# A change to a kernel

A Trainium2 kernel in Tile for eight cores. Each change is traced through the code before it is run; then its result is given, and at the end why.

## The inputs

From the reference program:

~~~python
D_MODEL = 1024
BATCH = 1
SEQ = 512
DEPTH = 1
CHUNK = 64
EPS = 1e-6
GMLP_BLOCK = 128
GMLP_GROUPS = 4
GMLP_GROUP_DIM = 128
GMLP_WIDTH = GMLP_GROUPS * GMLP_GROUP_DIM
HG_HEADS = 8
HG_DK = 128
HG_DV = D_MODEL // HG_HEADS
HG_WIDTH = HG_HEADS * HG_DK
HG_VWIDTH = HG_HEADS * HG_DV
N_BRANCH = 2
D_FF = 4 * D_MODEL
IN_SPLITS = (GMLP_WIDTH, GMLP_WIDTH, HG_WIDTH, HG_WIDTH, HG_VWIDTH, HG_VWIDTH, D_MODEL, D_MODEL)
IN_COLS = sum(IN_SPLITS)
kernel_name = "hybrid_gmlp_hgrn2_gated_trunk"
_drawn_inputs = setup_float32
def setup_float32(seed: int = 0) -> dict:
    key = jax.random.key(0)
    ks = jax.random.split(key, 16)
    n = jax.random.normal
    f32 = jnp.float32
    return {
        "x": n(ks[0], (BATCH, SEQ, D_MODEL), f32),
        "w_in": n(ks[1], (DEPTH, D_MODEL, IN_COLS), f32) * D_MODEL ** -0.5,
        "gmlp_ln_g": 1.0 + 0.05 * n(ks[2], (DEPTH, GMLP_WIDTH), f32),
        "gmlp_ln_b": 0.02 * n(ks[3], (DEPTH, GMLP_WIDTH), f32),
        "gmlp_ws": n(ks[4], (DEPTH, GMLP_GROUPS, GMLP_BLOCK, GMLP_BLOCK), f32) * GMLP_BLOCK ** -0.5,
        "gmlp_bs": 1.0 + 0.05 * n(ks[5], (DEPTH, GMLP_GROUPS, GMLP_BLOCK), f32),
        "w_up_a": n(ks[6], (DEPTH, GMLP_WIDTH, D_MODEL), f32) * GMLP_WIDTH ** -0.5,
        "hg_lb": 0.5 * n(ks[7], (DEPTH, HG_WIDTH), f32),
        "hg_norm_g": 1.0 + 0.05 * n(ks[8], (DEPTH, HG_DV), f32),
        "w_up_b": n(ks[9], (DEPTH, HG_VWIDTH, D_MODEL), f32) * HG_VWIDTH ** -0.5,
        "w_out": n(ks[10], (DEPTH, D_MODEL, D_MODEL), f32) * D_MODEL ** -0.5,
        "norm_mix": 1.0 + 0.05 * n(ks[11], (DEPTH, D_MODEL), f32),
        "norm_ffn": 1.0 + 0.05 * n(ks[12], (DEPTH, D_MODEL), f32),
        "w_ff1": n(ks[13], (DEPTH, D_MODEL, D_FF), f32) * D_MODEL ** -0.5,
        "w_ff2": n(ks[14], (DEPTH, D_FF, D_MODEL), f32) * (0.5 * D_FF ** -0.5),
        "final_norm": 1.0 + 0.05 * n(ks[15], (D_MODEL,), f32),
    }
def setup_float32(seed=0):
    import zlib
    import numpy as np
    out = dict(_drawn_inputs(seed))
    spreads = {}
    factors = {'gmlp_ln_g': 4.155,
     'gmlp_ln_b': 22.903,
     'gmlp_bs': 3.518,
     'hg_norm_g': 3.74,
     'norm_ffn': 3.98}
    for name, (base, spread) in spreads.items():
        noise = np.random.default_rng([zlib.crc32(name.encode()), seed]).standard_normal(out[name].shape)
        drawn = base * np.exp(spread * noise) if base else spread * noise
        out[name] = __import__('jax').numpy.asarray(drawn.astype(out[name].dtype))
    for name, factor in factors.items():
        out[name] = (out[name] * factor).astype(out[name].dtype)
    return out
def setup_inputs():
    return {k: jnp.asarray(v).astype(jnp.bfloat16) for k, v in setup_float32(0).items()}
~~~

## The kernel

This version passes the check below. Lines that stand in the diff are not repeated here, as marked.

~~~python
import numpy as np
import ml_dtypes
from concourse import mybir
import concourse.bass as bass
BF = mybir.dt.bfloat16
F32 = mybir.dt.float32
AF = mybir.ActivationFunctionType
AL = mybir.AluOpType
ALL = ("core_a", "core_b", "hbm")
EPS = 1e-6
def input_shard_spec():
    return {
        "w_ff1": (None, None, ALL),
        "w_ff2": (None, ALL, None),
        "gmlp_ws": (None, ("core_a", "core_b"), None, None),
        "gmlp_bs": (None, ("core_a", "core_b"), None),
        "gmlp_ln_g": (None, ALL),
        "gmlp_ln_b": (None, ALL),
    }
# ... lines 20 to 34 stand in the diff
    G8 = [list(range(8))]
    cb_np, cf_np = _consts()
    cb_d = nc.inline_tensor(cb_np, name="constb")
    cf_d = nc.inline_tensor(cf_np, name="constf")
    win = ins["w_in"][0].rearrange("(k p) c -> p k c", p=128)
    xin = ins["x"][0]
    PE, DVE, ACT, POOL = (mybir.EngineType.PE, mybir.EngineType.DVE, mybir.EngineType.Activation,
                          mybir.EngineType.Pool)
    def after(inst, other):
        tc.add_manual_dep(inst.ins, other.ins.name,
                          mybir.DependencyInfo(mybir.DependencyClass.Sync, mybir.DependencyReason.DATA),
                          reason="paced load")
    sb = tc.sbuf_pool(name="sb", bufs=1)
    pool = sb.__enter__()
    T = lambda shape, dt, name: pool.tile(shape, dt, name=name)
# ... lines 50 to 56 stand in the diff
    wf = T([128, 8, 128], BF, "wf")
    nc.sync.dma_start(out=wf[:], in_=win[:, :, bass.ds(pid * 128 + 2048, 128)])
    wq = T([128, 8, 128], BF, "wq")
    nc.sync.dma_start(out=wq[:], in_=win[:, :, bass.ds(pid * 128 + 1024, 128)])
    wuv = T([128, 8, 128], BF, "wuv")
    nc.sync.dma_start(out=wuv[:, :, 0:64], in_=win[:, :, bass.ds(pid * 64, 64)])
    nc.sync.dma_start(out=wuv[:, :, 64:128], in_=win[:, :, bass.ds(pid * 64 + 512, 64)])
    wi = T([128, 8, 128], BF, "wi")
    nc.sync.dma_start(out=wi[:], in_=win[:, :, bass.ds(pid * 128 + 3072, 128)])
    ws = T([128, 128], BF, "ws")
    lnr = T([1, 128], BF, "lnr")
    wo_ = T([128, 8, 128], BF, "wo_")
    nc.sync.dma_start(out=wo_[:], in_=win[:, :, bass.ds(pid * 128 + 4096, 128)])
    wg = T([128, 8, 256], BF, "wg")
    lg = nc.sync.dma_start(out=wg[:], in_=win[:, :, bass.ds(pid * 256 + 5120, 256)])
    fin = T([1, 1024], BF, "fin")
    cf = T([128, 256], F32, "cf")
    xo = T([64, 1024], BF, "xo")
    big = []
    def load(out, in_):
        i = nc.sync.dma_start(out=out, in_=in_)
        if len(big) >= 2:
            after(i, big[-2])
        big.append(i)
        return i
    load(xo[:], xin[bass.ds(pid * 64, 64), :])
    wua = T([128, 4, 1024], BF, "wua")
    uav = ins["w_up_a"][0].rearrange("(p a) m -> p a m", a=4)
    for i in range(2):
        load(wua[:, 2 * i:2 * i + 2, :], uav[:, 2 * i:2 * i + 2, :])
    wub = T([128, 8, 1024], BF, "wub")
    for i in range(4):
# ... lines 89 to 109 stand in the diff
    gr = T([128, 8, 2, 64], BF, "gr")
    gm = T([64, 8, 64], BF, "gm")
    gmr = T([128, 4, 64], BF, "gmr")
    ob = T([128, 8, 64], BF, "ob")
# ... lines 114 to 123 stand in the diff
    mh = T([128, 4], F32, "mh")
    nc.vector.memset(mh[:], -0.5)
    ones1 = T([1, 128], BF, "ones1")
# ... lines 127 to 138 stand in the diff
        junk = T([128, 2, 1024], BF, "junk")
        xs = T([128, 4, 1024], BF, "xs")
        hT = T([128, 8, 512], BF, "hT")
        vec = T([128, 18], F32, "vec")
        vmix = T([128, 8], F32, "vmix")
        def sq_act(j, c0, c1):
            nc.scalar.activation(junk[:, 0, c0:c1], x[:, j, c0:c1], AF.Square, accum_out=ssx[:, j, 0:1])
        def sq_dve(j, c0, c1, o):
            nc.vector.scalar_tensor_tensor(junk[:, 1, c0:c1], x[:, j, c0:c1], 1.0, x[:, j, c0:c1], AL.mult, AL.mult,
                                           accum_out=ssx[:, j, o:o + 1])
        def rstd(j, both):
            if both:
                nc.vector.scalar_tensor_tensor(rsx[:, j:j + 1], ssx[:, j, 0:1], 1024 * EPS, ssx[:, j, 1:2],
                                               AL.add, AL.add)
            else:
                nc.vector.tensor_scalar(rsx[:, j:j + 1], ssx[:, j, 0:1], 1024 * EPS, None, AL.add)
            nc.gpsimd.tensor_tensor(rsx[:, j:j + 1], rsx[:, j:j + 1], mh[:, 0:1], op=AL.pow)
        def scale(j):
            nc.vector.tensor_scalar(xs[:, j, :], x[:, j, :], rsx[:, j:j + 1], None, AL.mult)
        sig1 = T([1, 1], F32, "sig1")
        with tc.manual_schedule(engines={PE, DVE, ACT, POOL}):
            nc.scalar.activation(sig1[:], mh[0:1, 0:1], AF.Sigmoid)
            nc.gpsimd.dma_start(out=vecs[0:8, :], in_=ins["norm_mix"][0].rearrange("(k p) -> k p", p=128))
            nc.gpsimd.dma_start(out=vecs[8:16, :], in_=ins["norm_ffn"][0].rearrange("(k p) -> k p", p=128))
            nc.gpsimd.dma_start(out=vecs[16:17, :], in_=ins["hg_norm_g"][:, :])
            nc.gpsimd.dma_start(out=vecs[17:18, :], in_=ins["gmlp_bs"][0])
# ... lines 165 to 191 stand in the diff
                            j = 2 * h + jj
                            nc.tensor.transpose(tp[:, kk, 128 * jj:128 * jj + 128], xs[:, j, 128 * k:128 * k + 128],
                                                identb)
                    for kk in range(4):
                        k = 4 * k4 + kk
                        dst = hT[:, k, 256 * h:256 * h + 256]
                        if k4 == 0:
                            nc.scalar.activation(dst, tp[:, kk, :], AF.Copy, scale=vmix[:, k:k + 1])
                        else:
                            nc.vector.tensor_scalar(dst, tp[:, kk, :], vmix[:, k:k + 1], None, AL.mult)
            nc.gpsimd.dma_start(out=ws[:], in_=ins["gmlp_ws"][0, 0])
            nc.gpsimd.dma_start(out=lnr[:, 0:64], in_=ins["gmlp_ln_g"][:, :])
            nc.gpsimd.dma_start(out=lnr[:, 64:128], in_=ins["gmlp_ln_b"][:, :])
            nc.gpsimd.dma_start(out=fin[:], in_=ins["final_norm"][:].unsqueeze(0))
            nc.gpsimd.dma_start(out=cf[:], in_=cf_d[:, :])
        def proj_col(w, c0, name):
            p = ps.tile([128, 512], F32, name=name, tag="mm", bufs=3)
# ... lines 209 to 230 stand in the diff
            t2 = T([128, n], F32, f"tot{b}")
# ... lines 232 to 237 stand in the diff
            nc.vector.tensor_tensor(q0[:, sl], pq[:, sl], sq[:, sl], op=AL.mult)
            nc.vector.tensor_tensor(Pq[:, sl], q0[:, sl], f[:, sl], op=AL.mult)
        SA = ps.tile([128, 3, 4, 32], F32, name="SA", tag="sc", bufs=3)
        SB = ps.tile([128, 3, 4, 32], F32, name="SB", tag="sc", bufs=3)
        MM = T([128, 6, 4, 32], BF, "MM")
        def small(S, l, Q, h):
            for i in range(8 * h, 8 * h + 8):
                j, r = divmod(i, 4)
                nc.tensor.matmul(S[32 * r:32 * r + 32, l, j, :], Pk[:, 32 * i:32 * i + 32], Q[:, 32 * i:32 * i + 32],
                                 start=True, stop=True)
        def update(b, h):
            n = 256 // (2 * b)
            sl = slice(256 * h, 256 * h + 256)
# ... lines 251 to 264 stand in the diff
            for h in range(2):
# ... lines 266 to 271 stand in the diff
                j, h = divmod(m, 2)
# ... lines 273 to 315 stand in the diff
        nc.scalar.copy(wsT[:], wsp[:])
        nc.gpsimd.memset(wsT[64:128, 0:64], 0.0)
        lnp = ps.tile([128, 128], F32, name="lnp", tag="tp", bufs=2)
        nc.tensor.matmul(lnp[:], ones1[:], lnr[:], start=True, stop=True)
        lnb = T([128, 128], F32, "lnb")
        nc.scalar.copy(lnb[:], lnp[:])
        mv = T([128, 4, 2], F32, "mv")
        for j in range(4):
            nc.vector.bn_aggr(mv[:, j, :], sta[:, :, 6 * j:6 * j + 6])
        rl = T([128, 4], F32, "rl")
        nc.vector.tensor_scalar(rl[:], mv[:, :, 1], 4 * EPS, None, AL.add)
        nc.gpsimd.tensor_tensor(rl[:], rl[:], mh[:], op=AL.pow)
        vn = T([128, 4, 64], F32, "vn")
        vh = T([128, 4, 64], BF, "vh")
        for j in range(4):
            nc.vector.tensor_scalar(vn[:, j, :], g2[:, j, 64:128], mv[:, j, 0:1], rl[:, j:j + 1], AL.subtract, AL.mult)
        nc.vector.tensor_tensor(vn[:], vn[:], lnb[:, 0:64].unsqueeze(1).broadcast_to([128, 4, 64]), op=AL.mult)
        nc.vector.tensor_tensor(vh[:], vn[:], lnb[:, 64:128].unsqueeze(1).broadcast_to([128, 4, 64]), op=AL.add)
        pm = ps.tile([128, 4, 64], F32, name="pm", tag="tp", bufs=2)
        nc.tensor.matmul(pm[:], wsT[:], vh[:], start=True, stop=True)
        gmx = T([128, 4, 64], BF, "gmx")
        nc.vector.scalar_tensor_tensor(gmx[:], pm[:], vec[:, 17:18], g2[:, :, 0:64], AL.add, AL.mult)
        pgt = ps.tile([64, 512], BF, name="pgt", tag="tp", bufs=2)
        for j in range(4):
# ... lines 340 to 439 stand in the diff
            for i in range(4):
# ... lines 441 to 487 stand in the diff
~~~

## The check

Each version is built for the chip and then run in the instruction-level simulator with its race detector on. The run must end, and the outputs must be finite and agree with the reference within bounds. A version can fail by a data race, a semaphore race, a deadlock, NaN or inf, wrong values, a read of memory that it has not written, or a refusal by the build. The simulator fills memory that was never written with NaN and refuses most reads of bytes that still belong to an earlier tile. Tile gives a tile its slot at its first write; tiles of one tag take their slots in the order in which the code first writes them, while other ready work may be reordered; a deadlock over slots is found when the kernel is built. The race detector takes semaphore waits and drains, with what follows from them, as order. Queue order serves between TensorE's matmuls and transposes, except in the row-tile case below; on another engine it does not order a compute instruction's write after an earlier compute instruction's read, whatever the distance. It also counts as data races, when nothing orders them, two engines on one PSUM bank and 32-partition quadrant, reads included; two matmuls from different row tiles of one tiling mode into one bank and quadrant; and two Pool instructions in which different Q7 cores both read or both write the same 16 partitions, the cores being counted from each operand's start partition. A wait on an engine's compute instruction covers its earlier compute instructions. Most reads of SBUF or PSUM bytes last written under another tensor's name are refused, padding included.

## Change 1, to the kernel above

~~~diff
--- before.py
+++ after.py
@@ -20,15 +20,17 @@
 def _consts():
     p = np.arange(128)
     ident = np.eye(128, dtype=np.float32)
-    pair = (p[:, None] % 64 == p[None, :] % 64).astype(np.float32)
+    quad = (p[:, None] % 32 == p[None, :] % 32).astype(np.float32)
     s = np.arange(32)[:, None]
     t = np.arange(32)[None, :]
     ms = [(s == t)]
     for b in (1, 2, 4, 8, 16):
         ms.append((s // (2 * b) == t // (2 * b)) & (s % (2 * b) < b) & (t % (2 * b) >= b))
     masks = np.tile(np.concatenate([m.astype(np.float32) for m in ms], axis=1), (4, 1))
-    cb = np.concatenate([ident, masks], axis=1).astype(ml_dtypes.bfloat16)
-    cf = np.concatenate([ident, pair], axis=1)
+    c = np.arange(32)
+    sel = [(p[:, None] % 16 + 16 * i == c[None, :]).astype(np.float32) for i in range(2)]
+    cb = np.concatenate([ident, masks] + sel, axis=1).astype(ml_dtypes.bfloat16)
+    cf = np.concatenate([ident, quad], axis=1)
     return cb, cf
 def kernel(tc, ins, outs):
     nc = tc.nc
@@ -50,7 +52,7 @@
     x = T([128, 4, 1024], BF, "x")
     for j in range(4):
         nc.sync.dma_start(out=x[:, j, :], in_=xin[128 * j:128 * j + 128, :])
-    cb = T([128, 128 + 192], BF, "cb")
+    cb = T([128, 128 + 192 + 64], BF, "cb")
     nc.sync.dma_start(out=cb[:], in_=cb_d[:, :])
     pid = nc.sync.partition_id()
     vecs = T([18, 128], BF, "vecs")
@@ -89,21 +91,22 @@
         load(wub[:, 2 * i:2 * i + 2, :],
              ins["w_up_b"][0, 256 * i:256 * i + 256, :].rearrange("(k p) c -> p k c", p=128))
     wout = T([128, 8, 1024], BF, "wout")
-    wout_loads = [load(wout[:, 2 * i:2 * i + 2, :],
-                       ins["w_out"][0, 256 * i:256 * i + 256, :].rearrange("(k p) c -> p k c", p=128))
-                  for i in range(4)]
+    lwo = [load(wout[:, 2 * i:2 * i + 2, :],
+                ins["w_out"][0, 256 * i:256 * i + 256, :].rearrange("(k p) c -> p k c", p=128))
+           for i in range(4)]
     wf1 = T([128, 8, 512], BF, "wf1")
     for i in range(2):
         load(wf1[:, 4 * i:4 * i + 4, :],
              ins["w_ff1"][0, 512 * i:512 * i + 512, :].rearrange("(k p) c -> p k c", p=128))
     wf2 = T([128, 4, 1024], BF, "wf2")
-    wf2_loads = [load(wf2[:, 2 * i:2 * i + 2, :],
-                      ins["w_ff2"][0, 256 * i:256 * i + 256, :].rearrange("(k p) c -> p k c", p=128))
-                 for i in range(2)]
+    lw2 = [load(wf2[:, 2 * i:2 * i + 2, :],
+                ins["w_ff2"][0, 256 * i:256 * i + 256, :].rearrange("(k p) c -> p k c", p=128))
+           for i in range(2)]
     identb = cb[:, 0:128]
     masks = cb[:, 128:320].rearrange("p (l t) -> p l t", l=6)
     identf = cf[:, 0:128]
-    pairf = cf[:, 128:256]
+    quadf = cf[:, 128:256]
+    sel = [cb[:, 320:352], cb[:, 352:384]]
     st = T([128, 24], F32, "st")
     sta = T([128, 8, 24], F32, "sta")
     gt = T([128, 2, 8, 64], BF, "gt")
@@ -114,10 +117,10 @@
     obr = T([128, 8, 64], BF, "obr")
     xs2 = [T([128, 4, 64], BF, f"xs2_{i}") for i in range(2)]
     xr2 = [T([128, 8, 4, 64], BF, f"xr2_{i}") for i in range(2)]
-    f2s = [T([128, 8, 256], BF, f"f2s_{i}") for i in range(2)]
-    f2r = [T([128, 8, 256], BF, f"f2r_{i}") for i in range(2)]
-    fo = T([128, 512], BF, "fo")
-    fr = T([128, 8, 512], BF, "fr")
+    f2s = [T([128, 1024], BF, f"f2s_{i}") for i in range(4)]
+    f2r = [T([128, 1024], BF, f"f2r_{i}") for i in range(4)]
+    fo = [T([128, 256], BF, f"fo_{i}") for i in range(2)]
+    fr = [T([128, 8, 256], BF, f"fr_{i}") for i in range(2)]
     SC = T([128, 4, 512], BF, "SC")
     warm = T([128, 512], BF, "warm")
     nc.vector.memset(warm[:], 0.0)
@@ -127,12 +130,13 @@
     nc.vector.memset(ones1[:], 1.0)
     scd = SC[:].rearrange("p a (c t) -> p (a c) t", t=128)[:, 0:16:5, :]
     nc.vector.memset(scd, 0.0)
-    ccm = tc.collective(replica_groups=G8, sems=9,
-                        shared_outs=[t[:] for t in (sta, gr, gmr, obr, xr2[0], xr2[1], f2r[0], f2r[1], fr)])
+    ccm = tc.collective(replica_groups=G8, sems=12,
+                        shared_outs=[t[:] for t in (sta, gr, gmr, obr, *xr2, *f2r, *fr)])
     cc = ccm.__enter__()
     def send(i, dst, src, **kw):
         inc = cc.remote_dma_broadcast_einops(dst[:], src[:], remote_sem=cc.sems[i], **kw)
         cc.wait_inc(cc.sems[i], inc, acquire=[dst[:]])
+        return cc.last_trigger
     with tc.psum_pool(name="psA", bufs=1) as ps:
         ssx = T([128, 4, 2], F32, "ssx")
         rsx = T([128, 4], F32, "rsx")
@@ -165,27 +169,27 @@
             wp = ps.tile([128, 512], F32, name="wp", tag="mm", bufs=3)
             for i in range(22):
                 nc.tensor.matmul(wp[:], warm[:, 0:128], warm[:], start=True, stop=True)
-            sq_dve(0, 0, 1024, 0)
+            sq_act(0, 0, 1024)
+            sq_dve(1, 512, 1024, 1)
             rstd(0, False)
-            sq_act(1, 0, 1024)
-            rstd(1, False)
+            sq_act(1, 0, 512)
+            rstd(1, True)
             scale(0)
-            sq_act(2, 0, 512)
-            sq_dve(2, 512, 1024, 1)
-            rstd(2, True)
+            sq_act(2, 0, 1024)
             scale(1)
-            sq_act(3, 0, 512)
-            sq_dve(3, 512, 1024, 1)
+            rstd(2, False)
+            sq_dve(3, 640, 1024, 1)
+            sq_act(3, 0, 640)
             rstd(3, True)
             vp = ps.tile([128, 18], BF, name="vp", tag="sc", bufs=3)
             nc.tensor.transpose(vp[:], vecs[:], identb[0:18, 0:18])
+            scale(2)
             nc.vector.tensor_copy(vec[:], vp[:])
             nc.vector.tensor_scalar(vmix[:], vec[:, 0:8], 32.0, None, AL.mult)
-            scale(2)
             scale(3)
             for h in range(2):
                 for k4 in range(2):
-                    tp = ps.tile([128, 4, 256], BF, name="tp", tag="tp", bufs=2)
+                    tp = ps.tile([128, 4, 256], BF, name="tp", tag="tp" if h == 0 else "mm", bufs=3 if h else 2)
                     for kk in range(4):
                         k = 4 * k4 + kk
                         for jj in range(2):
@@ -209,22 +213,50 @@
             for k in range(8):
                 nc.tensor.matmul(p[:], w[:, k, c0:c0 + 128], hT[:, k, :], start=(k == 0), stop=(k == 7))
             return p
-        def proj_row(w, name):
-            p = ps.tile([128, 4, 128], F32, name=name, tag="mm", bufs=3)
+        fills = []
+        done = {}
+        def queue_rows(w, name, post):
+            box = {}
+            def mm(j, k):
+                if not box:
+                    box[0] = ps.tile([128, 4, 128], F32, name=name, tag="mm", bufs=3)
+                nc.tensor.matmul(box[0][:, j, :], hT[:, k, 128 * j:128 * j + 128], w[:, k, :],
+                                 start=(k == 0), stop=(k == 7))
+                if j == 3 and k == 7:
+                    post(box[0])
             for j in range(4):
                 for k in range(8):
-                    nc.tensor.matmul(p[:, j, :], hT[:, k, 128 * j:128 * j + 128], w[:, k, :],
-                                     start=(k == 0), stop=(k == 7))
-            return p
+                    fills.append((mm, j, k))
+        def fill(n):
+            for _ in range(min(n, len(fills))):
+                mm, j, k = fills.pop(0)
+                mm(j, k)
+        er = T([128, 4, 128], F32, "er")
+        g2 = T([128, 4, 128], F32, "g2")
+        def post_uv(puv):
+            nc.scalar.activation(er[:], puv[:], AF.Erf, scale=0.7071067811865476)
+            nc.vector.scalar_tensor_tensor(g2[:], er[:], 1.0, puv[:], AL.add, AL.mult)
+            for j in range(4):
+                nc.vector.bn_stats(st[:, 6 * j:6 * j + 6], g2[:, j, 64:128])
+            send(0, sta, st, repeat="R p f -> S p R f")
+        V = T([128, 4, 128], BF, "V")
+        def post_i(pi):
+            nc.scalar.copy(V[:], pi[:])
+        so = T([128, 4, 128], F32, "so")
+        szo = T([128, 4, 128], BF, "szo")
+        def post_o(po_):
+            nc.scalar.activation(so[:], po_[:], AF.Sigmoid)
+            nc.vector.tensor_tensor(szo[:], po_[:], so[:], op=AL.mult)
+        queue_rows(wuv, "puv", post_uv)
+        queue_rows(wi, "pi", post_i)
+        queue_rows(wo_, "po_", post_o)
+        ms = tc.manual_schedule(engines={PE})
+        ms.__enter__()
         pf = proj_col(wf, 0, "pf")
         f = T([128, 512], F32, "f")
         Pk = T([128, 512], BF, "Pk")
         nc.scalar.activation(f[:], pf[:], AF.Sigmoid)
         nc.scalar.activation(Pk[:], pf[:], AF.Sigmoid, scale=-1.0)
-        pq = proj_col(wq, 0, "pq")
-        sq = T([128, 512], F32, "sq")
-        q0 = T([128, 512], BF, "q0")
-        Pq = T([128, 512], BF, "Pq")
         tots = [f]
         for b in (1, 2, 4, 8, 16, 32, 64):
             n = 512 // (2 * b)
@@ -232,6 +264,10 @@
             tv = tots[-1][:].rearrange("p (n h) -> p n h", h=2)
             nc.vector.tensor_tensor(t2[:], tv[:, :, 0], tv[:, :, 1], op=AL.mult)
             tots.append(t2)
+        pq = proj_col(wq, 0, "pq")
+        sq = T([128, 512], F32, "sq")
+        q0 = T([128, 512], BF, "q0")
+        Pq = T([128, 512], BF, "Pq")
         for h in range(2):
             sl = slice(256 * h, 256 * h + 256)
             nc.scalar.activation(sq[:, sl], pq[:, sl], AF.Sigmoid)
@@ -251,14 +287,15 @@
             tv = tots[b.bit_length() - 1][:].rearrange("p (n h) -> p n h", h=2)[:, n * h:n * h + n]
             q4 = Pq[:, sl].rearrange("p (n h b) -> p n h b", h=2, b=b)
             k4 = Pk[:, sl].rearrange("p (n h b) -> p n h b", h=2, b=b)
-            nc.vector.tensor_tensor(q4[:, :, 1, :], q4[:, :, 1, :], tv[:, :, 0:1].broadcast_to([128, n, b]), op=AL.mult)
-            if b == 64:
+            if b == 64 and h == 1:
                 for i in range(2):
                     nc.scalar.activation(k4[:, i, 0, :], k4[:, i, 0, :], AF.Copy, scale=tv[:, i, 1:2])
-                return
-            eng = nc.vector if h == 0 else nc.gpsimd
-            eng.tensor_tensor(k4[:, :, 0, :], k4[:, :, 0, :], tv[:, :, 1:2].broadcast_to([128, n, b]), op=AL.mult)
+            else:
+                eng = nc.gpsimd if h == 1 else nc.vector
+                eng.tensor_tensor(k4[:, :, 0, :], k4[:, :, 0, :], tv[:, :, 1:2].broadcast_to([128, n, b]), op=AL.mult)
+            nc.vector.tensor_tensor(q4[:, :, 1, :], q4[:, :, 1, :], tv[:, :, 0:1].broadcast_to([128, n, b]), op=AL.mult)
         mb = masks.unsqueeze(2).broadcast_to([128, 6, 4, 32])
+        fill(18)
         for h in range(2):
             small(SA, 0, q0, h)
         for l, b in enumerate((1, 2, 4, 8, 16)):
@@ -266,6 +303,9 @@
                 S, li = (SA, l + 1) if l < 2 else (SB, l - 2)
                 small(S, li, Pq, h)
                 update(b, h)
+                fill(5)
+            if l == 2:
+                nc.vector.tensor_tensor(MM[:, 0:3], SA[:], mb[:, 0:3], op=AL.mult)
         O1 = ps.tile([128, 4, 128], F32, name="O1", tag="sc", bufs=3)
         for h2 in range(2):
             for m in range(4 * h2, 4 * h2 + 4):
@@ -273,43 +313,79 @@
                 nc.tensor.matmul(O1[64 * h:64 * h + 32, j, 64 * h + 32:64 * h + 64], Pk[:, 64 * m:64 * m + 32],
                                  Pq[:, 64 * m + 32:64 * m + 64], start=True, stop=True)
             update(32, h2)
-        nc.vector.tensor_tensor(MM[:, 0:3], SA[:], mb[:, 0:3], op=AL.mult)
+            fill(4)
         nc.vector.tensor_tensor(MM[:, 3:6], SB[:], mb[:, 3:6], op=AL.mult)
-        M3 = ps.tile([128, 4, 32], F32, name="M3", tag="tp", bufs=2)
-        for l in range(6):
-            nc.tensor.matmul(M3[:], identb, MM[:, l], start=(l == 0), stop=(l == 5))
-        for r in range(4):
-            nc.scalar.copy(scd[32 * r:32 * r + 32, :, 32 * r:32 * r + 32], M3[32 * r:32 * r + 32])
         O1b = ps.tile([128, 4, 64], F32, name="O1b", tag="sc", bufs=3)
         for h2 in range(2):
             for j in range(2 * h2, 2 * h2 + 2):
                 nc.tensor.matmul(O1b[0:64, j, :], Pk[:, 128 * j:128 * j + 64], Pq[:, 128 * j + 64:128 * j + 128],
                                  start=True, stop=True)
             update(64, h2)
+            fill(4)
+        M3 = ps.tile([128, 4, 32], F32, name="M3", tag="tp", bufs=2)
+        for l in range(6):
+            nc.tensor.matmul(M3[:], identb, MM[:, l], start=(l == 0), stop=(l == 5))
+        O3 = ps.tile([128, 2, 128], F32, name="O3", tag="sc", bufs=3)
+        for p2 in range(2):
+            nc.tensor.matmul(O3[:, p2, :], Pk[:, 256 * p2:256 * p2 + 128], Pq[:, 256 * p2 + 128:256 * p2 + 256],
+                             start=True, stop=True)
+        nc.vector.tensor_scalar(Pk[:, 0:128], Pk[:, 0:128], tots[7][:, 1:2], None, AL.mult)
+        nc.vector.tensor_scalar(Pq[:, 384:512], Pq[:, 384:512], tots[7][:, 2:3], None, AL.mult)
+        for r in range(4):
+            nc.scalar.copy(scd[32 * r:32 * r + 32, :, 32 * r:32 * r + 32], M3[32 * r:32 * r + 32])
         for h in range(2):
             dst = scd[64 * h:64 * h + 32, :, 64 * h + 32:64 * h + 64]
             nc.scalar.copy(dst, O1[64 * h:64 * h + 32, :, 64 * h + 32:64 * h + 64])
         nc.scalar.copy(scd[0:64, :, 64:128], O1b[0:64])
-        O3 = ps.tile([128, 2, 128], F32, name="O3", tag="sc", bufs=3)
-        for p2 in range(2):
-            nc.tensor.matmul(O3[:, p2, :], Pk[:, 256 * p2:256 * p2 + 128], Pq[:, 256 * p2 + 128:256 * p2 + 256],
-                             start=True, stop=True)
-        nc.scalar.activation(Pk[:, 0:128], Pk[:, 0:128], AF.Copy, scale=tots[7][:, 1:2])
-        nc.vector.tensor_scalar(Pq[:, 384:512], Pq[:, 384:512], tots[7][:, 2:3], None, AL.mult)
         nc.scalar.copy(SC[:, 0, 128:256], O3[:, 0, :])
-        nc.scalar.copy(SC[:, 2, 384:512], O3[:, 1, :])
+        fill(4)
         O2 = ps.tile([128, 2, 256], F32, name="O2", tag="sc", bufs=3)
         for s2 in range(2):
             nc.tensor.matmul(O2[:, s2, :], Pk[:, 128 * s2:128 * s2 + 128], Pq[:, 256:512], start=True, stop=True)
-        nc.scalar.copy(SC[:, 0:2, 256:512], O2[:])
-        puv = proj_row(wuv, "puv")
-        er = T([128, 4, 128], F32, "er")
-        nc.scalar.activation(er[:], puv[:], AF.Erf, scale=0.7071067811865476)
-        g2 = T([128, 4, 128], F32, "g2")
-        nc.vector.scalar_tensor_tensor(g2[:], er[:], 1.0, puv[:], AL.add, AL.mult)
-        for j in range(4):
-            nc.vector.bn_stats(st[:, 6 * j:6 * j + 6], g2[:, j, 64:128])
-        send(0, sta, st, repeat="R p f -> S p R f")
+        nc.vector.tensor_copy(SC[:, 2, 384:512], O3[:, 1, :])
+        nc.scalar.copy(SC[:, 0, 256:512], O2[:, 0])
+        nc.vector.tensor_copy(SC[:, 1, 256:512], O2[:, 1])
+        fill(96)
+        po = ps.tile([128, 4, 128], F32, name="po", tag="mm", bufs=3)
+        oss = T([128, 4], F32, "oss")
+        ors = T([128, 4], F32, "ors")
+        jo = T([128, 4, 128], BF, "jo")
+        on = T([128, 4, 128], BF, "on")
+        pot = ps.tile([128, 512], BF, name="pot", tag="tp", bufs=2)
+        def o_half(h):
+            for j in range(2 * h, 2 * h + 2):
+                for s in range(j + 1):
+                    nc.tensor.matmul(po[:, j, :], SC[:, s, 128 * j:128 * j + 128], V[:, s, :],
+                                     start=(s == 0), stop=(s == j))
+            sl = slice(2 * h, 2 * h + 2)
+            for j in range(2 * h, 2 * h + 2):
+                nc.scalar.activation(jo[:, j, :], po[:, j, :], AF.Square, accum_out=oss[:, j:j + 1])
+            nc.vector.tensor_scalar(ors[:, sl], oss[:, sl], 1.0 / 128, EPS, AL.mult, AL.add)
+            nc.gpsimd.tensor_tensor(ors[:, sl], ors[:, sl], mh[:, sl], op=AL.pow)
+            for j in range(2 * h, 2 * h + 2):
+                nc.vector.scalar_tensor_tensor(on[:, j, :], po[:, j, :], ors[:, j:j + 1], szo[:, j, :],
+                                               AL.mult, AL.mult)
+        def o_tr(h):
+            for j in range(2 * h, 2 * h + 2):
+                nc.tensor.transpose(pot[:, 128 * j:128 * j + 128], on[:, j, :], identb)
+            nc.vector.tensor_scalar(ob[:, 4 * h:4 * h + 4].rearrange("p s f -> p (s f)"),
+                                    pot[:, 256 * h:256 * h + 256], vec[:, 16:17], None, AL.mult)
+        o_half(0)
+        o_half(1)
+        pg0 = ps.tile([128, 512], F32, name="pg0", tag="mm", bufs=3)
+        pg1 = ps.tile([128, 512], F32, name="pg1", tag="mm", bufs=3)
+        def gate(p, i, k0, k1):
+            for k in range(k0, k1):
+                nc.tensor.matmul(p[:], wg[:, k, 128 * i:128 * i + 128], hT[:, k, :], start=(k == 0), stop=(k == 7))
+        gate(pg0, 0, 0, 3)
+        o_tr(0)
+        gate(pg0, 0, 3, 6)
+        o_tr(1)
+        trig_o = send(3, obr, ob, rearrange="R p S f -> S p R f")
+        gate(pg0, 0, 6, 8)
+        gate(pg1, 1, 0, 8)
+        for i, pg in enumerate((pg0, pg1)):
+            nc.scalar.activation(gt[:, i].rearrange("p s f -> p (s f)"), pg[:], AF.Sigmoid)
         wsp = ps.tile([128, 128], BF, name="wsp", tag="tp", bufs=2)
         nc.tensor.transpose(wsp[:], ws[:], identb)
         wsT = T([128, 128], BF, "wsT")
@@ -340,100 +416,84 @@
             nc.tensor.transpose(pgt[:, 128 * j:128 * j + 128], gmx[:, j, :], identb)
         nc.scalar.activation(gm[:].rearrange("p s f -> p (s f)"), pgt[:], AF.Copy, scale=0.5)
         send(2, gmr, gm, rearrange="R (b a) S f -> S (R b) a f", sizes=dict(a=4, b=16))
-        pi = proj_row(wi, "pi")
-        V = T([128, 4, 128], BF, "V")
-        nc.scalar.copy(V[:], pi[:])
-        po_ = proj_row(wo_, "po_")
-        so = T([128, 4, 128], F32, "so")
-        nc.scalar.activation(so[:], po_[:], AF.Sigmoid)
-        szo = T([128, 4, 128], BF, "szo")
-        nc.vector.tensor_tensor(szo[:], po_[:], so[:], op=AL.mult)
-        po = ps.tile([128, 4, 128], F32, name="po", tag="mm", bufs=3)
-        oss = T([128, 4], F32, "oss")
-        ors = T([128, 4], F32, "ors")
-        jo = T([128, 4, 128], BF, "jo")
-        on = T([128, 4, 128], BF, "on")
-        pot = ps.tile([128, 512], BF, name="pot", tag="tp", bufs=2)
-        for h in range(2):
-            for j in range(2 * h, 2 * h + 2):
-                for s in range(j + 1):
-                    nc.tensor.matmul(po[:, j, :], SC[:, s, 128 * j:128 * j + 128], V[:, s, :],
-                                     start=(s == 0), stop=(s == j))
-            sl = slice(2 * h, 2 * h + 2)
-            for j in range(2 * h, 2 * h + 2):
-                nc.scalar.activation(jo[:, j, :], po[:, j, :], AF.Square, accum_out=oss[:, j:j + 1])
-            nc.vector.tensor_scalar(ors[:, sl], oss[:, sl], 1.0 / 128, EPS, AL.mult, AL.add)
-            nc.gpsimd.tensor_tensor(ors[:, sl], ors[:, sl], mh[:, sl], op=AL.pow)
-            for j in range(2 * h, 2 * h + 2):
-                nc.vector.scalar_tensor_tensor(on[:, j, :], po[:, j, :], ors[:, j:j + 1], szo[:, j, :],
-                                               AL.mult, AL.mult)
-                nc.tensor.transpose(pot[:, 128 * j:128 * j + 128], on[:, j, :], identb)
-        nc.vector.tensor_scalar(ob[:].rearrange("p s f -> p (s f)"), pot[:], vec[:, 16:17], None, AL.mult)
-        send(3, obr, ob, rearrange="R p S f -> S p R f")
-        for i in range(2):
-            pg = proj_col(wg, 128 * i, f"pg{i}")
-            nc.scalar.activation(gt[:, i].rearrange("p s f -> p (s f)"), pg[:], AF.Sigmoid)
         send(1, gr, gt, rearrange="R p i S f -> S p R i f")
-    for k in range(8):
-        nc.vector.tensor_scalar(wf1[:, k, :], wf1[:, k, :], vec[:, 8 + k:9 + k], None, AL.mult)
+        ms.__exit__(None, None, None)
+    after(lwo[3], trig_o)
+    ms = tc.manual_schedule(engines={PE})
+    ms.__enter__()
     with tc.psum_pool(name="psB", bufs=1, reuse_waits="tile") as ps:
-        pxo = ps.tile([128, 8, 64], BF, name="pxo", tag="m", bufs=1)
+        def mpool():
+            return dict(tag="m", bufs=1)
+        pxo = ps.tile([128, 8, 64], BF, name="pxo", **mpool())
         for k in range(8):
             nc.tensor.transpose(pxo[:, k, :], xo[:, 128 * k:128 * k + 128], identb[0:64, 0:64])
         xoT = T([128, 8, 64], F32, "xoT")
-        nc.vector.tensor_copy(xoT[:], pxo[:])
-        pfn = ps.tile([128, 512], F32, name="pfn", tag="m", bufs=1)
-        for g in range(2):
-            nc.tensor.matmul(pfn[64 * g:64 * g + 64, :], ones1[:, 0:64], fin[:, 512 * g:512 * g + 512],
-                             start=True, stop=True)
-        finb = T([128, 512], F32, "finb")
+        nc.scalar.copy(xoT[:], pxo[:])
+        xoG = T([128, 8, 64], F32, "xoG")
+        for k in range(8):
+            nc.gpsimd.tensor_scalar(xoG[:, k, :], xoT[:, k, :], vec[:, 8 + k:9 + k], None, AL.mult)
+        pfn = ps.tile([128, 256], F32, name="pfn", **mpool())
+        for g in range(4):
+            nc.tensor.matmul(pfn[32 * g:32 * g + 32, :], ones1[:, 0:32], fin[:, 256 * g:256 * g + 256],
+                             start=True, stop=True, tile_position=(0, 32 * g))
+        finb = T([128, 256], F32, "finb")
         nc.scalar.copy(finb[:], pfn[:])
-        ya = ps.tile([128, 8, 64], F32, name="ya", tag="y", bufs=2)
+        grv = gr[:].rearrange("p r i f -> p (r i) f")
+        ya = ps.tile([128, 8, 64], F32, name="ya", tag="y", bufs=3)
         for m in range(8):
             for a in range(4):
                 nc.tensor.matmul(ya[:, m, :], wua[:, a, 128 * m:128 * m + 128], gmr[:, a, :],
                                  start=(a == 0), stop=(a == 3))
         mA = T([128, 8, 64], F32, "mA")
-        grv = gr[:].rearrange("p r i f -> p (r i) f")
         nc.vector.tensor_tensor(mA[:], ya[:], grv[:, 0:8, :], op=AL.mult)
-        yb = ps.tile([128, 8, 64], F32, name="yb", tag="y", bufs=2)
         mB = T([128, 8, 64], F32, "mB")
         mix = T([128, 8, 64], BF, "mix")
         for hh in range(2):
-            for m in range(4 * hh, 4 * hh + 4):
-                for k in range(8):
-                    nc.tensor.matmul(yb[:, m, :], wub[:, k, 128 * m:128 * m + 128], obr[:, k, :],
-                                     start=(k == 0), stop=(k == 7))
-            sl = slice(4 * hh, 4 * hh + 4)
-            nc.vector.tensor_tensor(mB[:, sl], yb[:, sl], grv[:, 8 + 4 * hh:12 + 4 * hh, :], op=AL.mult)
-            nc.vector.tensor_tensor(mix[:, sl], mB[:, sl], mA[:, sl], op=AL.add)
-        x2T = T([128, 8, 64], F32, "x2T")
-        for hh in range(2):
-            px = ps.tile([128, 4, 64], F32, name="px", tag="y", bufs=2)
+            yb = ps.tile([128, 4, 64], F32, name="yb", tag="y", bufs=3)
             for mm in range(4):
                 m = 4 * hh + mm
                 for k in range(8):
-                    nc.tensor.matmul(px[:, mm, :], wout[:, k, 128 * m:128 * m + 128], mix[:, k, :],
+                    nc.tensor.matmul(yb[:, mm, :], wub[:, k, 128 * m:128 * m + 128], obr[:, k, :],
                                      start=(k == 0), stop=(k == 7))
             sl = slice(4 * hh, 4 * hh + 4)
-            nc.vector.tensor_tensor(xs2[hh][:], px[:], xoT[:, sl], op=AL.add)
-            send(4 + hh, xr2[hh], xs2[hh], repeat="R p m f -> S p R m f")
-            nc.vector.tensor_tensor(x2T[:, sl], px[:], xoT[:, sl], op=AL.add)
-        pxr = ps.tile([128, 512], F32, name="pxr", tag="y", bufs=2)
-        for m in range(8):
-            g, c = divmod(m, 4)
-            nc.tensor.matmul(pxr[64 * g:64 * g + 64, 128 * c:128 * c + 128], x2T[:, m, :], identf,
-                             start=True, stop=True)
-        x2r = T([128, 512], F32, "x2r")
+            nc.vector.tensor_tensor(mB[:, sl], yb[:], grv[:, 8 + 4 * hh:12 + 4 * hh, :], op=AL.mult)
+            nc.vector.tensor_tensor(mix[:, sl], mB[:, sl], mA[:, sl], op=AL.add)
+        x2T = T([128, 8, 64], F32, "x2T")
+        px = [ps.tile([128, 4, 64], F32, name=f"px{i}", tag=f"h{i}", bufs=1) for i in range(2)]
+        for kh in range(2):
+            for hh in range(2):
+                for mm in range(4):
+                    m = 4 * hh + mm
+                    for k in range(4 * kh, 4 * kh + 4):
+                        nc.tensor.matmul(px[hh][:, mm, :], wout[:, k, 128 * m:128 * m + 128], mix[:, k, :],
+                                         start=(mm == 0 and k == 0), stop=(k == 7), skip_group_check=True)
+                if kh == 1:
+                    for mm in range(4):
+                        m = 4 * hh + mm
+                        nc.vector.scalar_tensor_tensor(xs2[hh][:, mm, :], px[hh][:, mm, :], vec[:, 8 + m:9 + m],
+                                                       xoG[:, m, :], AL.mult, AL.add)
+                    trig_x = send(4 + hh, xr2[hh], xs2[hh], repeat="R p m f -> S p R m f")
+        for hh in range(2):
+            sl = slice(4 * hh, 4 * hh + 4)
+            nc.vector.tensor_tensor(x2T[:, sl], px[hh][:], xoT[:, sl], op=AL.add)
+        after(lw2[0], trig_x)
+        wpb = ps.tile([128, 512], F32, name="wpb", tag="y", bufs=3)
+        for i in range(6):
+            nc.tensor.matmul(wpb[:], warm[:, 0:128], warm[:], start=True, stop=True)
+        pxr = ps.tile([128, 2, 256], F32, name="pxr", tag="y", bufs=3)
+        for h in range(2):
+            for c in range(2):
+                for g in range(4):
+                    nc.tensor.matmul(pxr[32 * g:32 * g + 32, h, 128 * c:128 * c + 128],
+                                     x2T[:, 2 * g + c, 32 * h:32 * h + 32], identf,
+                                     start=True, stop=True, tile_position=(0, 32 * g))
+        x2r = T([128, 2, 256], F32, "x2r")
         nc.scalar.copy(x2r[:], pxr[:])
-        j2 = T([128, 512], BF, "j2")
-        ss2 = T([128, 1], F32, "ss2")
-        nc.scalar.activation(j2[:], x2r[:], AF.Square, accum_out=ss2[:])
-        pss = ps.tile([128, 1], F32, name="pss", tag="m", bufs=1)
-        nc.tensor.matmul(pss[:], pairf, ss2[:], start=True, stop=True)
-        a2 = T([128, 1], F32, "a2")
-        nc.vector.tensor_scalar(a2[:], pss[:], 1.0 / 1024, EPS, AL.mult, AL.add)
-        nc.vector.reciprocal(a2[:], a2[:])
+        j2 = T([128, 2, 256], BF, "j2")
+        ss2 = T([128, 2], F32, "ss2")
+        for h in range(2):
+            nc.scalar.activation(j2[:, h], x2r[:, h], AF.Square, accum_out=ss2[:, h:h + 1])
+        pss = ps.tile([128, 2], F32, name="pss", **mpool())
         ph = [ps.tile([128, 512], F32, name=f"ph{i}", tag=f"h{i}", bufs=1) for i in range(4)]
         hid = T([128, 4, 512], BF, "hid")
         for hh in range(2):
@@ -441,47 +501,57 @@
                 for mm in range(4):
                     k = 4 * hh + mm
                     nc.tensor.matmul(ph[i][:], wf1[:, k, 128 * i:128 * i + 128],
-                                     xr2[hh][:, :, mm, :], start=(k == 0), stop=(k == 7))
+                                     xr2[hh][:, :, mm, :].rearrange("p R (q r) -> p q R r", q=4),
+                                     start=(k == 0), stop=(k == 7))
+            if hh == 0:
+                nc.tensor.matmul(pss[:], quadf, ss2[:], start=True, stop=True)
+        a2 = T([128, 2], F32, "a2")
+        nc.vector.tensor_scalar(a2[:], pss[:], 1.0 / 1024, EPS, AL.mult, AL.add)
+        nc.vector.reciprocal(a2[:], a2[:])
         for i in range(4):
-            rl1 = T([128, 512], F32, f"rl1_{i}")
-            nc.scalar.activation(rl1[:], ph[i][:], AF.Relu)
-            nc.vector.tensor_tensor(hid[:, i, :], rl1[:], ph[i][:], op=AL.mult)
+            nc.vector.scalar_tensor_tensor(hid[:, i, :], ph[i][:], 0.0, ph[i][:], AL.max, AL.mult)
+    ov = outs[0].flatten().rearrange("(R h p c) -> h p R c", R=8, h=2, p=128)
     with tc.psum_pool(name="psC", bufs=1, reuse_waits="tile") as ps:
-        x3 = T([128, 512], F32, "x3")
+        x3 = T([128, 2, 256], F32, "x3")
         ss3 = T([128, 2], F32, "ss3")
-        for pc in range(2):
-            for s2 in range(4):
-                p2 = ps.tile([128, 2, 256], F32, name="p2", tag="f2", bufs=6)
-                for sx in range(2):
-                    s = 2 * s2 + sx
-                    for k in range(4):
-                        for g in range(2):
-                            nc.tensor.matmul(p2[64 * g:64 * g + 64, sx, :], hid[:, k, 64 * s:64 * s + 64],
-                                             wf2[:, k, 512 * g + 256 * pc:512 * g + 256 * pc + 256],
-                                             start=(k == 0), stop=(k == 3))
-                if s2 % 2 == 0:
-                    nc.scalar.copy(f2s[pc][:, 2 * s2:2 * s2 + 2, :], p2[:])
-                else:
-                    nc.vector.tensor_copy(f2s[pc][:, 2 * s2:2 * s2 + 2, :], p2[:])
-            send(6 + pc, f2r[pc], f2s[pc], rearrange="R p S f -> S p R f")
-        for pc in range(2):
-            pr = ps.tile([128, 256], F32, name="pr", tag="fs", bufs=2)
-            for r in range(8):
-                nc.tensor.matmul(pr[:], identb, f2r[pc][:, r, :], start=(r == 0), stop=(r == 7))
-            sl = slice(256 * pc, 256 * pc + 256)
-            nc.vector.scalar_tensor_tensor(x3[:, sl], pr[:], a2[:], x2r[:, sl], AL.mult, AL.add)
-            nc.scalar.activation(j2[:, sl], x3[:, sl], AF.Square, accum_out=ss3[:, pc:pc + 1])
-        pss3 = ps.tile([128, 2], F32, name="pss3", tag="fs", bufs=2)
-        nc.tensor.matmul(pss3[:], pairf, ss3[:], start=True, stop=True)
         r3 = T([128, 2], F32, "r3")
-        nc.vector.tensor_copy(r3[:], pss3[:])
-        nc.vector.tensor_tensor(r3[:, 0:1], r3[:, 0:1], r3[:, 1:2], op=AL.add)
-        nc.vector.tensor_scalar(r3[:, 0:1], r3[:, 0:1], 1.0 / 1024, EPS, AL.mult, AL.add)
-        nc.gpsimd.tensor_tensor(r3[:, 0:1], r3[:, 0:1], mh[:, 0:1], op=AL.pow)
-        nc.vector.scalar_tensor_tensor(fo[:], x3[:], r3[:, 0:1], finb[:], AL.mult, AL.mult)
-        send(8, fr, fo, repeat="R p f -> S p R f")
+        prs = {}
+        def ffn2(q):
+            p2 = [ps.tile([128, 512], F32, name="p2", tag="f2", bufs=6) for c in range(2)]
+            for k in range(4):
+                for c in range(2):
+                    nc.tensor.matmul(p2[c][:], hid[:, k, 128 * q:128 * q + 128], wf2[:, k, 512 * c:512 * c + 512],
+                                     start=(k == 0), stop=(k == 3))
+            nc.scalar.copy(f2s[q][:, 0:512], p2[0][:])
+            nc.vector.tensor_copy(f2s[q][:, 512:1024], p2[1][:])
+            send(6 + q, f2r[q], f2s[q], rearrange="R (S b) f -> S (R b) f", sizes=dict(b=16))
+        def gather(q):
+            h, i = divmod(q, 2)
+            if i == 0:
+                prs[h] = ps.tile([128, 256], F32, name="pr", tag="fs", bufs=2)
+            for g in range(4):
+                nc.tensor.matmul(prs[h][32 * g:32 * g + 32, :], sel[i], f2r[q][:, 256 * g:256 * g + 256],
+                                 start=(i == 0), stop=(i == 1), tile_position=(0, 32 * g))
+        def finish(h):
+            nc.vector.scalar_tensor_tensor(x3[:, h], prs[h][:], a2[:, h:h + 1], x2r[:, h], AL.mult, AL.add)
+            nc.scalar.activation(j2[:, h], x3[:, h], AF.Square, accum_out=ss3[:, h:h + 1])
+            pss3 = ps.tile([128, 1], F32, name="pss3", tag="fs", bufs=2)
+            nc.tensor.matmul(pss3[:], quadf, ss3[:, h:h + 1], start=True, stop=True)
+            nc.vector.tensor_scalar(r3[:, h:h + 1], pss3[:], 1.0 / 1024, EPS, AL.mult, AL.add)
+            nc.gpsimd.tensor_tensor(r3[:, h:h + 1], r3[:, h:h + 1], mh[:, 0:1], op=AL.pow)
+            nc.vector.scalar_tensor_tensor(fo[h][:], x3[:, h], r3[:, h:h + 1], finb[:], AL.mult, AL.mult)
+            send(10 + h, fr[h], fo[h], repeat="R (g r) f -> S (r g) R f", sizes=dict(g=4))
+            nc.sync.dma_start(out=ov[h], in_=fr[h][:])
+        ffn2(0)
+        ffn2(1)
+        ffn2(2)
+        gather(0)
+        ffn2(3)
+        gather(1)
+        finish(0)
+        gather(2)
+        gather(3)
+        finish(1)
+    ms.__exit__(None, None, None)
     ccm.__exit__(None, None, None)
-    ov = outs[0][0].rearrange("(R r) (g c) -> g r R c", r=64, g=2)
-    for g in range(2):
-        (nc.sync if g == 0 else nc.scalar).dma_start(out=ov[g], in_=fr[64 * g:64 * g + 64])
     sb.__exit__(None, None, None)
~~~

### Trace

1. The hunks in order, with what each touches.
- `_consts`: `pair` becomes `quad` (mod 32). Two 32-column `sel` blocks are appended to `cb`, and `cb` widens from 320 to 384 columns.
- Loads: lists renamed `lwo` and `lw2`; `quadf` and `sel` views added.
- Buffers: `f2s`/`f2r` become four tiles of 1024, `fo`/`fr` two halves. `sems=12`, and `send` returns `cc.last_trigger`.
- Norm: the squares are split differently between ACT and DVE, and the second pair of `tp` tiles moves to tag `mm`.
- Projections: row projections are queued in `fills` and spread through the scan, with PE order fixed by `manual_schedule`.
- Scan: `update` changes engines; the copies into `SC` are split between ACT and DVE.
- Output of the scan: `o_half`, `o_tr` and `gate` replace the later loops.
- psB: `xs2` carries the norm_ffn factor through `xoG`; `px` accumulates in two passes; `pxr` uses four column tiles; `hid` comes from one DVE instruction.
- psC: `ffn2`, `gather` and `finish` run per quarter and half, and the output is stored per half.

2. Constants. Columns are 128 + 6·32 + 2·32 = 384, matching `T([128, 128 + 192 + 64]...)`; `sel` reads 320:352 and 352:384. The DMA of `cb_d` writes all of them.

3. Semaphores. Indices used are 0 `sta`, 1 `gr`, 2 `gmr`, 3 `obr`, 4–5 `xr2`, 6–9 `f2r`, 10–11 `fr`: twelve, each sent once, and `shared_outs` lists the same twelve tiles.

4. SBUF growth. `f2s` and `f2r` keep 8 KiB each, `fr` and `fo` keep their totals, `xoG` adds 2 KiB, and four `rl1` tiles (8 KiB) go. No pressure is added.

5. Do the psA slots cycle? Banks are mm 3 + tp 2 + sc 3 = 8.
- First writes of `mm`: wp, tp, tp, pf, pq, puv, pi, po_, po, pg0, pg1. pi needs pf (read by the sigmoids), po_ needs pq (read into `q0`), po needs puv (read into `g2`), pg0 needs pi (copied to `V`), pg1 needs po_ (read into `szo`). Every reader depends only on earlier PE work.
- `sc`: vp, SA, SB, O1, O1b, O3, O2. O1b needs SA, freed by the `MM[:, 0:3]` product at `l == 2`. O3 needs SB, freed by `MM[:, 3:6]`. O2 needs O1, freed by the `scd` copies, which wait on M3 and O1 already issued.
- `tp`: tp, tp, M3, pot, wsp, lnp, pm, pgt. lnp needs pot, freed by the `ob` writes. No cycle.

6. Fill count. 18 + 10·5 + 2·4 + 2·4 + 4 = 88 of 96, and `fill(96)` takes the last 8. `puv` ends at 32, `pi` at 64, `po_` at 96, so `V` and `szo` are traced before `o_half`. Each projection has its own bank, and its four groups run one after another, so a `start` clears bits only of finished groups.

7. Norm order. DVE runs `sq_dve(1)`, rstd 0, rstd 1, scale 0, scale 1, rstd 2, `sq_dve(3)`, rstd 3, scale 2, vec, vmix, scale 3. ACT runs squares 0, 1, 2, 3. `rstd(1, True)` and `rstd(3, True)` add both written columns; the other two read column 0 only. Complete, without a cycle.

8. Scan reads by two engines. `O2[:, 0]` goes to ACT and `O2[:, 1]` to DVE from one bank, and O3 likewise. Can they collide? Tile serialises any same-bank pair of two engines within a tensor, reads included, so this closes.

9. Manual dependencies. `after(lwo[3], trig_o)`: `ob` needs wuv, wi, wo_, wg and the scan, none paced behind `lwo[3]`. `after(lw2[0], trig_x)`: px needs wout and earlier loads, while wf2 is first read in `ffn2`. No printed edge leads back.

10. The px passes. In `start=(mm == 0 and k == 0)` the first matmul clears its bank's bits; groups mm 1–3 find them clear and overwrite, and pass kh=1 adds. px[0] and px[1] sit in different banks (`h0`, `h1`). By the Trainium skill's PSUM page, one `first_mm` per bank with disjoint columns is sound.

11. psB and psC slots. psB is m 1 + y 3 + h0–h3 4 = 8; ph0 and ph1 wait for the x2T adds. psC is f2 6 + fs 2 = 8; fs runs pr, pss3, pr, pss3, and the second pr follows the x3 read in `finish(0)`. Both close.

12. Indices of the FFN.
- Moving data is ordered (q, R, r), r=16, so hid columns 128q.. hold 16 tokens of each of 8 cores, p2 partition (S b). The send lands at (R b).
- `sel[i]` sums the eight R for each b into row 16i + b. Row 32g + 16i + b, columns 256g.., matches `x2r` and `finb`.
- The store: 65536R + 32768h + 256(4r+g) + c is token 64R+32h+r, column 256g+c. Correct.
- The per-channel factor: px·g + xo·g equals the old scaling of `wf1`.

13. The square of the relu. Before: ACT wrote `rl1` in SBUF, and DVE multiplied `rl1` by `ph[i]`, one PSUM input. Now `nc.vector.scalar_tensor_tensor(hid[:, i, :], ph[i][:], 0.0, ph[i][:], AL.max, AL.mult)`. Are both tensor inputs in PSUM? `ph` is `ps.tile(... tag=f"h{i}")` in `psB`, so yes, both. The Trainium skill's PSUM page states that a VectorE instruction may take at most one tensor input from PSUM, and that with two the chip reads the second as zeros, without an error. The exceptions named are pointer scalars and the match-load pairs; 0.0 is an immediate and this opcode is neither pair.

14. Consequence. With i=0: max(ph, 0)·0 = 0 (finite inputs), and the same for i=1, 2, 3. `hid` is all zeros, every p2 and pr is zero, and x3 = 0·a2 + x2r = x2r. The output becomes the final norm of the residual alone. `norm_ffn` carries a factor of 3.98, squared by the relu square, so the missing FFN term is not small. Everything stays finite.

15. Ranking. The certain fault on every schedule is the two-PSUM read in step 13. Slots, semaphores, dependencies and indices close. If the builder enforces the rule the outcome would be a refusal, and a simulator that does not model it would let the version through; the stated behaviour is silent zeros. The forecast is wrong values from a zero FFN branch.

Verdict before the run: it gives wrong values (chance of passing: 36 in 100).

### Result

The version was refused by the build.

~~~text
AssertionError: scalar_tensor_tensor: in0 and in1 cannot both be in PSUM; an instruction reads at most one non-scalar input from PSUM (copy one to SBUF first)
~~~

## Trying a fix

Step 13 found this fault: in0 and in1 of the message are the two `ph[i][:]` operands of the `hid` instruction, both in PSUM. One must come from SBUF. Separately, `outs[0].flatten()` asks a DRAM tensor handle for a method it lacks, so `rearrange` flattens instead.

~~~diff
--- before.py
+++ after.py
@@ -509,7 +509,9 @@
         nc.vector.tensor_scalar(a2[:], pss[:], 1.0 / 1024, EPS, AL.mult, AL.add)
         nc.vector.reciprocal(a2[:], a2[:])
+        rl1 = [T([128, 512], F32, f"rl1_{i}") for i in range(2)]
         for i in range(4):
-            nc.vector.scalar_tensor_tensor(hid[:, i, :], ph[i][:], 0.0, ph[i][:], AL.max, AL.mult)
-    ov = outs[0].flatten().rearrange("(R h p c) -> h p R c", R=8, h=2, p=128)
+            nc.scalar.activation(rl1[i % 2][:], ph[i][:], AF.Relu)
+            nc.vector.tensor_tensor(hid[:, i, :], rl1[i % 2][:], ph[i][:], op=AL.mult)
+    ov = outs[0][0].rearrange("s d -> (s d)").rearrange("(R h p c) -> h p R c", R=8, h=2, p=128)
     with tc.psum_pool(name="psC", bufs=1, reuse_waits="tile") as ps:
         x3 = T([128, 2, 256], F32, "x3")
~~~

The product now reads `rl1` from SBUF and only `ph[i]` from PSUM, and the store view is the same flat order reached through an access pattern. Two `rl1` tiles take 4 KiB where four took 8 KiB, and Tile orders their reuse. Later faults may still be hidden: the permuted partitions in the send of `fo`, the dependencies on later triggers, and the fixed TensorE order. The trace closes these, but no run has reached them. Chance of passing: 66 in 100.

The patched version passed the check.

The pass confirms the cure on the builder and the simulator; the patched version was not run on a chip. No order beyond the product's own need is added, except that two `rl1` tiles serve four products, so later relus wait for earlier products. It gives up the single-instruction `hid`. The `ov` hunk was not tested alone, and nothing printed shows that the handle lacks `flatten`, so the reason given for that hunk is not borne out by a run.

## Why change 1 failed

The rule that decides is in the message itself: an instruction reads at most one non-scalar input from PSUM. The Trainium skill's PSUM page states the same limit for VectorE tensor inputs. That both names denote one tile does not help, and 0.0 is an immediate, so it is neither of the two. Before the change the relu went through `rl1` in SBUF, which left the product one PSUM input.

The trace in hindsight. Step 13 found the deciding line and the rule, and step 15 even named refusal as a possibility. The error is the choice in step 15: "the stated behaviour is silent zeros" was taken as what the check would show. That sentence describes what the chip does with such an instruction; it says nothing of whether the builder lets one be made. The check builds each version first, and a limit of one PSUM input can be read from the operands alone, so the build can enforce it. The zeros of step 14 are therefore never reached in the check: the build makes no program.

Step 4's saving of 8 KiB belongs to the refused version; the patched version takes 4 KiB of it back with two `rl1` tiles. The dependencies of step 9 stand unchanged in the patched version.

To carry over. When a change fuses a two-step computation into one VectorE instruction, look up where each tensor input is allocated: pointer scalars and the match-load pairs apart, two in PSUM is a build refusal, even when both are the same tile. A skill page's account of what the chip does with an illegal operand does not foretell how the check fails.
